# A change to a kernel

A Trainium2 kernel in raw Bass. Each change is traced through the code before it is run; then its result is given, and at the end why.

## The inputs

From the reference program:

~~~python
D_MODEL = 1024
BATCH = 1
SEQ = 128
DEPTH = 1
DEC_BATCH = 1
DEC_SEQ = 512
PAST_LEN = 128
GRID_W = 64
N_HEADS = 4
D_QK = 64
D_V = 128
ATTN_W = N_HEADS * D_V
CONV_W = D_MODEL - ATTN_W
CONV_K = 3
IN_W = 3 * ATTN_W + 3 * CONV_W
N_GROUPS = 4
EXP_PER_GROUP = 4
N_EXPERTS = N_GROUPS * EXP_PER_GROUP
TOP_K = 2
D_EXPERT = 512
ROPE_BASE = 10000.0
Q_BLOCK = 128
EPS = 1e-6
kernel_name = "hymba_diffattn_shortconv_hiermoe_dit_step"
_drawn_inputs = setup_inputs
def setup_inputs(seed: int = 0) -> dict:
    key = jax.random.key(seed)
    ks = jax.random.split(key, 26)
    def nrm(k, shape, s):
        return jax.random.normal(k, shape, jnp.float32) * s
    D = D_MODEL
    return {
        "x_prompt": nrm(ks[0], (BATCH, SEQ, D), 1.0),
        "x_sample": nrm(ks[1], (DEC_BATCH, DEC_SEQ, D), 1.0),
        "cache_k": nrm(ks[2], (DEC_BATCH, DEPTH, N_HEADS, PAST_LEN, 2 * D_QK), 1.0),
        "cache_v": nrm(ks[3], (DEC_BATCH, DEPTH, N_HEADS, PAST_LEN, D_V), 1.0),
        "c": nrm(ks[4], (DEC_BATCH, D), 1.0),
        "c_ctx": nrm(ks[5], (D,), 1.0),
        "w_mod": nrm(ks[6], (DEPTH, D, 6 * D), 0.5 * D ** -0.5),
        "b_mod": nrm(ks[7], (DEPTH, 6 * D), 0.02),
        "g_pre1": 1.0 + nrm(ks[8], (DEPTH, D), 0.02),
        "g_post1": 1.0 + nrm(ks[9], (DEPTH, D), 0.02),
        "g_pre2": 1.0 + nrm(ks[10], (DEPTH, D), 0.02),
        "g_post2": 1.0 + nrm(ks[11], (DEPTH, D), 0.02),
        "w_in": nrm(ks[12], (DEPTH, D, IN_W), D ** -0.5),
        "conv_w": nrm(ks[13], (DEPTH, CONV_K, CONV_W), CONV_K ** -0.5),
        "lambda_q1": nrm(ks[14], (DEPTH, D_QK), 0.1),
        "lambda_k1": nrm(ks[15], (DEPTH, D_QK), 0.1),
        "lambda_q2": nrm(ks[16], (DEPTH, D_QK), 0.1),
        "lambda_k2": nrm(ks[17], (DEPTH, D_QK), 0.1),
        "subln_g": 1.0 + nrm(ks[18], (DEPTH, D_V), 0.02),
        "w_o": nrm(ks[19], (DEPTH, D, D), D ** -0.5),
        "w_router_group": nrm(ks[20], (DEPTH, D, N_GROUPS), D ** -0.5),
        "w_router_expert": nrm(ks[21], (DEPTH, D, N_EXPERTS), D ** -0.5),
        "w_exp_gate": nrm(ks[22], (DEPTH, N_EXPERTS, D, D_EXPERT), D ** -0.5),
        "w_exp_up": nrm(ks[23], (DEPTH, N_EXPERTS, D, D_EXPERT), D ** -0.5),
        "w_exp_down": nrm(ks[24], (DEPTH, N_EXPERTS, D_EXPERT, D), D_EXPERT ** -0.5),
    }
def setup_inputs(seed=0):
    import zlib
    import numpy as np
    out = dict(_drawn_inputs(seed))
    spreads = {}
    factors = {'g_post2': 23.811, 'lambda_q1': 10.934}
    for name, (base, spread) in spreads.items():
        noise = np.random.default_rng([zlib.crc32(name.encode()), seed]).standard_normal(out[name].shape)
        drawn = base * np.exp(spread * noise) if base else spread * noise
        out[name] = __import__('jax').numpy.asarray(drawn.astype(out[name].dtype))
    for name, factor in factors.items():
        out[name] = (out[name] * factor).astype(out[name].dtype)
    return out
~~~

## The kernel

This version passes the check below. Parts that the changes do not touch are left out, as marked.

~~~python
import itertools
import math
from contextlib import ExitStack
import concourse.bass as bass
from concourse import mybir
F32 = mybir.dt.float32
F32R = mybir.dt.float32r
I32 = mybir.dt.int32
U32 = mybir.dt.uint32
ALU = mybir.AluOpType
ACT = mybir.ActivationFunctionType
AX = mybir.AxisListType.X
P = 128
D = 1024
KC = D // P
L_LAT, L_CTX, L_PAST = 512, 128, 128
TB = (L_LAT + L_CTX) // P
# ... lines 18 to 21 left out
N = 512
# ... lines 23 to 27 left out
N_MOD, N_IN, N_O = 6 * D // N, 3, 2
MOD_EARLY = 4
# ... lines 30 to 39 left out
def build(nc, a):
# ... lines 41 to 46 left out
    mod_d = nc.dram_tensor("mod_rows", [2, 6 * D], F32).ap()
    h2_d = nc.dram_tensor("token_rows", [TOK, D], F32).ap()
    os_d = nc.dram_tensor("expert_rows", [XS_TILES * P, D], F32).ap()
    ctx = ExitStack()
    with ctx:
        def sb(name, shape, dt=F32):
            return ctx.enter_context(nc.sbuf_tensor(name, shape, dt))
        def sem(name):
            return ctx.enter_context(nc.semaphore(name))
        raw = sb("raw_ring", [P, RAW, QUARTER])
        spl = sb("split_ring", [P, SPLIT, 2, QUARTER], F32R)
        hs = sb("split_rows", [P, 2, KC * TOK], F32R)
        condz = sb("cond_columns", [P, KC, 32])
        sel = sb("row_sums", [P, 2])
        x = sb("x_rows", [P, TB, D])
        catT_mem = sb("catT_mem", [P, KC * TOK])
        qkv = sb("qkv_mem", [P, 8 * D + 512])
        work = sb("work", [P, 2048])
        ident = sb("ident", [P, P])
        ones = sb("ones", [P, P])
        tri = sb("tri", [P, P])
        small = sb("small", [P, 256])
        lists = sb("token_lists", [P, 28], U32)
        rows_now = sb("rows_now", [P, 4], U32)
        steer = sb("steer", [1, 32], I32)
        iota = sb("iota_consts", [P, 64])
        wr = sb("router_weights", [P, KC, GROUPS + NEXP])
        ps = ctx.enter_context(nc.psum_tensor("ps", [P, 8, N], F32))
        psf = ps[:, :, :].rearrange("p b n -> p (b n)")
        xf = x[:, :, :].rearrange("p b d -> p (b d)")
        hS = hs[:, :, :].rearrange("p c (k t) -> p c k t", k=KC)
        cS = hs[:, :, :].rearrange("p c (b k t) -> p c b k t", b=TB, k=KC)
        catT = catT_mem[:, :].rearrange("p (b k t) -> p b k t", b=TB, k=KC)
        h2 = catT_mem[:, :].rearrange("p (b d) -> p b d", b=TB)
        rope = catT_mem[:, 3584:4096].rearrange("p (b c d) -> p b c d", b=4, c=2)
        ck = catT_mem[:, 3072:3584].rearrange("p (h d) -> p h d", h=H)
        qT = qkv[:, 0:H * TOK].rearrange("p (b h t) -> p b h t", b=TB, h=H)
        kT = qkv[:, 2560:2560 + H * 768].rearrange("p (h t) -> p h t", h=H)
        V = qkv[:, 5632:5632 + 6 * N].rearrange("p (b n) -> p b n", b=6)
        def col(i, n=1):
            return small[:, i:i + n]
        gpre1 = col(16, 8)
        convw = col(24, 12).rearrange("p (t c) -> p t c", t=3)
        subg = col(36)
        lamq = col(37, 2)
        A1 = col(40, 16).rearrange("p (c k) -> p c k", c=2)
        B1 = col(56, 16).rearrange("p (c k) -> p c k", c=2)
        ssq, rt, rstd = col(84, 5), col(89, 5), col(94, 5)
        lamp = col(99)
        nlam = col(100)
        epsc = col(101)
        lamw = col(102, 4)
        gate = col(106, 10).rearrange("p (j b) -> p j b", j=2)
        nm = col(116, 4).rearrange("p (u c) -> p u c", c=2)
        r2, tco = col(120, 2), col(122, 2)
        em, vv, fr = col(124, 4), col(128, 4), col(132, 4)
        rto = col(136, 4)
        ss2, rt2, rs2 = col(140, 5), col(145, 5), col(150, 5)
        ss3, rt3, rs3 = col(155, 5), col(160, 5), col(165, 5)
        ss4, rt4, rs4 = col(170, 5), col(175, 5), col(186, 5)
        sm = col(192, 40).rearrange("p (u c) -> p u c", c=2)
        oss = col(232, 20)
        logit = sb("logits", [P, TB, GROUPS + NEXP])
        rawl = [sem(f"raw_loaded{i}") for i in range(MOE_RAW)]
        early = [sem(f"early_loaded{i}") for i in range(8)]
        x_in = [sem(f"x_in{b}") for b in range(TB)]
        x_again = [sem(f"x_again{b}") for b in range(TB)]
        S = {n: sem(n) for n in ("yg1 mod_v list_mm lists_in list_ready early_ready dn_last last_rows y_mm cv_hi cv_lo "
            "stage_in cond_in vec_tr rope_in ck_in cv_in wr_in "
            "hi lo cond_rows cond_tr cond_cols sel_ready zero_pads bmod_in hf_lat hf_ctx cat_hi cat_lo xT_lo aT_lo consts rms1 xn_ready "
            "lam_prod lam_mm lam_cp lam_exp "
            "mod_q mod_ev mod_sum mod_row col_mm a1_ready modst0 modst1 modout0 modout1 h_tr h_trc hT_lat hT_ctx "
            "z_mm roped v_done qk_tr qkT conv_mm conv_c conv_u conv_y cache_out "
            "s_mm neg_max exp0 exp1 p_ready p_tr pt_act pv_mm o_evac o_var o_root o_norm o_tr o_cat "
            "gate1_in scale2_in shift2_in gate2_in "
            "wo_mm wo_ev x2s rt2s rt3s h2s h2_tr h2T_ev lg_mm "
            "count_in first_oh first_half oh_ready cum_mm steer_ready zero_src zeroed h2_out list_col "
            "xs_in0 xs_in1 xs_tr xT_act g_mm u_mm sil act_a a_tr aT_ev dn_mm o_act os_out0 os_out1 "
            "ysq yrt yout y_dma dve_chain act_chain pool_chain").split()}
        def quarters(kind, c, lo=0, hi=4):
# ... lines 127 to 138 stand in the diff
            SPLITS[10 + i] = quarters("conv", 0, i, i + 1)
        STEP_SPLITS = {}
        for u, item, lo, hi in ((0, ("conv", 1), 0, 2), (1, ("conv", 1), 2, 4), (2, ("conv", 2), 0, 2), (3, ("conv", 2), 2, 3),
                                (4, ("conv", 2), 3, 4), (5, ("conv", 3), 0, 2), (6, ("conv", 3), 2, 3), (7, ("conv", 3), 3, 4),
                                (8, ("o", 0), 0, 2), (9, ("o", 0), 2, 3), (10, ("o", 0), 3, 4), (11, ("o", 1), 0, 2),
                                (12, ("o", 1), 2, 4)):
            STEP_SPLITS[u] = quarters(*item, lo, hi)
        ring = quarters("in", 0)
        for g in range(2, 3 * TB):
            ring += half(HALVES[g]) if g in HALVES else []
            ring += SPLITS.get(g, [])
            ring += [("mod", c, r) for c, r in ROWS.get(g, ())]
        for u in range(13):
            ring += STEP_SPLITS[u]
        at_ring = {item: q for q, item in enumerate(ring)}
        split_order = ([("in", c) for c in range(N_IN)] + [("conv", c) for c in range(4)] + [("o", c) for c in range(N_O)])
        place = {item: n for n, item in enumerate(split_order)}
        PRE_Q = len(ring)
        PRE_S = 4 * len(split_order)
        assert PRE_Q == PRE_S + 4 * (N_MOD - MOD_EARLY) and PRE_Q % RAW == 0
        raw_count, raw_value = [0] * RAW, []
        for q in range(PRE_Q):
            raw_count[q % RAW] += 48 if ring[q][0] == "conv" else 16
            raw_value.append(raw_count[q % RAW])
        def weight(n, k, c, lo=0, hi=N):
            o = (k % 2) * N
            return spl[:, (4 * n + k // 2) % SPLIT, c, o + lo:o + hi]
        def conv_weight(n, k, c, part):
            o = (k % 2) * 3 * P + part * P
            return spl[:, (4 * n + k // 2) % SPLIT, c, o:o + P]
        bias_early = catT_mem[:, 0:MOD_EARLY * N]
        rows_early = [catT_mem[:, 2048:2560], catT_mem[:, 2560:3072]]
        junk = catT_mem[:, 4096:5120]
        rows_late = [xf[:, 0:512], xf[:, 512:1024]]
        norm_of = {4: "g_post1", 5: "g_post1", 8: "g_pre2", 9: "g_pre2", 10: "g_post2", 11: "g_post2"}
        crow = work[0:2 * KC, 0:P]
        vrow = work[0:23, P:2 * P]
# ... lines 176 to 184 stand in the diff
            r = 3072 + 512 * (c % 2)
            return xf[0:2, s:s + 512], xf[0:2, s + 512:s + 1024], xf[0:2, r:r + 512]
        MODST = {}
        cnt = [0, 0]
        for c in range(MOD_EARLY, N_MOD):
            cnt[c % 2] += 32 if c in norm_of else 16
            MODST[c] = cnt[c % 2]
        UNITS = [(h, i) for i in range(TB) for h in range(H)]
        LAST = len(UNITS) - 1
        SC = (0, 1024)
        pt_ps = psf[:, 2048:2688]
        o_ps = ps[:, 5, 128:256]
        CONV_BANK = 6
        WO_BANK = (6, 6, 6, 0, 2)
        p_mem = [xf[:, 0:640], xf[:, 640:1280]]
        e2_mem = xf[:, 1280:1920]
        pt_mem = xf[:, 1920:2560]
        o_rows = xf[:, 2560:3072].rearrange("p (h d) -> p h d", h=H)
        def keys_of(u):
            return KEYS if BLOCKS[UNITS[u][1]] < CTX else L_CTX
        CONV = [(g, k) for g in range(12) for k in range(KC)]
        WO = [(i, j, k) for i in range(TB) for j in range(N_O) for k in range(0, KC, 2)]
        Cst = work[:, 0:TOK]
        CU = work[:, 656:656 + TOK + 4]
        CUl, CUc = CU[:, 0:EDGE], CU[:, EDGE:TOK + 4]
        taps = work[:, 0:TOK + 2]
        zero_rows = work[:, 1536:2048]
        def two(ap, o, step):
            return ap[:, o:o + 2 * step].rearrange("p (b t) -> p b t", b=2)[:, :, 0:P]
        gate1 = work[:, 0:2048].rearrange("p (c d) -> p c d", c=2)
        scale2, shift2 = raw[:, 0:2, :], raw[:, 2:4, :]
        gate2 = qkv[:, 4096:6144].rearrange("p (c d) -> p c d", c=2)
        h2T = [qkv[:, 6144:7168], qkv[:, 7168:8192]]
        def lin(tile, a, b):
            i, c = tile
            return a * c + b if i is None else i * (2 * a) + (a * c + b)
        def pos(tile, j, r):
            return 12 * tile[1] - 4 + 4 * j + r + (4 if tile[0] is None and tile[1] == 0 else 0)
        def moe_split_slot(tile, j, r):
            return (PRE_S + pos(tile, j, r)) % SPLIT
        def moe_raw(tile, j, r):
            n = pos(tile, j, r) % MOE_RAW
            if n < 4:
                return qkv[:, 2048 + 1024 * n:3072 + 1024 * n]
            if n < 8:
                return raw[:, n - 4, :]
            o = (0, 1024, 6144, 7168)[n - 8]
            return qkv[:, o:o + 1024]
        def moe_sem(tile, j, r):
            n = pos(tile, j, r) % MOE_RAW
            return rawl[n - 4] if 4 <= n < 8 else rawl[RAW + (n if n < 4 else n - 4)]
        def moe_lo(tile, j, r):
            n = PRE_S + pos(tile, j, r) + 1
            return n if tile[0] is None else tile[0] * 24 + n
        def moe_loaded(tile, j, r):
            n = pos(tile, j, r)
            v = (raw_count[n % MOE_RAW - 4] if 4 <= n % MOE_RAW < 8 else 0) + 16 * (n // MOE_RAW + 1)
            return v if tile[0] is None else tile[0] * 32 + v
        xtile = [catT_mem[:, 0:1024], catT_mem[:, 1024:2048]]
        ostage = [catT_mem[:, 2048:3072], catT_mem[:, 3072:4096]]
        act_rows = qkv[:, 8192:8704]
        xS = hs[:, :, 0:1024].rearrange("p c (k t) -> p c k t", k=KC)
        aS = hs[:, :, 1024:1536].rearrange("p c (k t) -> p c k t", k=4)
        sil = work[:, 640:1152]
        last_g = work[:, 1408:2048]
        last_cols = small[:, 0:4]
        last_gate = small[:, 4:5]
        last_place = small[:, 5:10]
        LISTS = XS_TILES - 1
        tokid = iota[:, 16:26]
        tokid1 = iota[:, 26:36]
        list_oh = hs[:, 0, 1536:2816].rearrange("p (m s) -> p m s", m=2 * TB)
        list_val = hs[:, 1, 1536:1836].rearrange("p (m t) -> p m t", m=2 * TB)
        list_ps = ps[:, 7, 256:286]
        early_idx = sb("early_slots", [P, 2, TB], U32)
        LAST_BANKS = (0, 2, 6, 4, 0)
        ZERO_ROW = 2 * MAX_PAIRS * P
        oneh = work[:, 0:640].rearrange("p (b s) -> p b s", b=TB)
        count = condz[:, :, :].rearrange("p k c -> p (k c)")[:, 0:P]
        gathered = [sem(f"gathered{b}") for b in range(TB)]
# ... lines 265 to 284 left out
        def _(sp):
# ... lines 286 to 296 left out
            def quarter_free(q):
                kind, c, r = ring[q]
                if kind == "mod" and c in BY_ROWS:
                    sp.wait_ge(S["mod_v"], 4 * BY_ROWS.index(c) + r + 1)
                elif kind == "mod":
                    sp.wait_ge(S["mod_q"], 4 * (MOD_EARLY + BY_MM.index(c)) + r + 1)
# ... lines 303 to 331 left out
            sp.wait_ge(S["modout0"], 16 * (N_MOD - MOD_EARLY) // 2)
            sp.wait_ge(S["modout1"], 16 * (N_MOD - MOD_EARLY) // 2)
# ... lines 334 to 348 left out
            def expert_quarters(tile, j, src, e):
                for r in range(4):
                    out = moe_raw(tile, j, r)
                    n = pos(tile, j, r)
                    if tile[0] is None and n < MOE_RAW:
                        if n == 4:
                            sp.wait_ge(S["h2s"], TB)
                        elif n == 10:
# ... lines 357 to 396 left out
        def _(pool):
# ... lines 398 to 431 left out
            stage_mod(MOD_EARLY)
            stage_mod(MOD_EARLY + 1)
            for c in range(MOD_EARLY, N_MOD):
                pool.wait_ge(S["mod_row"], c - MOD_EARLY + 1)
                pool.dma_start(mod_d[:, c * N:(c + 1) * N], mod_mem(c)[2]).then_inc(S[f"modout{c % 2}"], 16)
                if c + 2 < N_MOD:
                    stage_mod(c + 2)
            pool.wait_ge(S["mod_q"], 4 * (MOD_EARLY + len(BY_MM)))
            pool.wait_ge(S["mod_v"], 4 * len(BY_ROWS))
# ... lines 441 to 445 left out
            pool.wait_ge(S["roped"], 2 * TB)
# ... lines 447 to 490 left out
        def _(act):
# ... lines 492 to 505 left out
            act.dma_start(bias_early[0:2, :], a["b_mod"][:, 0:MOD_EARLY * N].broadcast_to([2, MOD_EARLY * N])).then_inc(S["bmod_in"], 16)
# ... lines 507 to 549 left out
            def mod_rows_out(c):
                n = BY_MM.index(c)
                act.wait_ge(S["mod_q"], 4 * (MOD_EARLY + n + 1))
                if n >= 2:
                    act.wait_ge(S["mod_sum"], BY_MM[n - 2] - MOD_EARLY + 1)
# ... lines 555 to 567 left out
            for g in range(3, 3 * TB):
                if g >= 2 * TB + 1:
                    v_out(g - 2 * TB - 1)
                if SUM_AT.get(g) in BY_MM:
                    mod_rows_out(SUM_AT[g])
# ... lines 573 to 575 left out
                elif g == 5:
                    q_out(2)
                    q_out(3)
                elif g == 6:
                    q_out(4)
                elif 7 <= g <= 12:
# ... lines 582 to 584 left out
                if g == 2 * TB:
                    act.wait_ge(S["roped"], 2 * TB)
# ... lines 587 to 663 left out
            def split_expert(tile, j, quarters=range(4)):
                for r in quarters:
                    if tile[0] is None and tile[1] == 0:
                        act.wait_ge(S["wo_mm"], TB)
                    elif tile[0] is None and j < 2:
# ... lines 669 to 674 left out
            for u in range(LAST + 1):
# ... lines 676 to 679 left out
                elif u == 17:
# ... lines 681 to 688 left out
                elif u == 17:
                    mixer_root(1)
                elif u == 15:
                    x2_square(0)
                elif u == 18:
# ... lines 694 to 698 left out
                elif u == 12:
                    conv_hi(1)
                    conv_hi(2)
                elif u == 13:
                    conv_hi(3)
                elif u == 14:
# ... lines 705 to 710 left out
                elif u == 16:
# ... lines 712 to 801 left out
        def _(dve):
# ... lines 803 to 887 left out
            def rope_rows(g):
# ... lines 889 to 893 left out
                if b == CTX:
                    nc.vector.tensor_copy(qr(g), src).then_inc(S["roped"], 1)
                    return
                if g >= 1:
                    dve.wait_ge(S["roped"], g)
# ... lines 899 to 913 left out
                tt(qr(g), t1, t2, ALU.add).then_inc(S["roped"], 1)
            def mod_row(c):
                brow, grow, row = mod_mem(c)
                dve.wait_ge(S["mod_sum"], c - MOD_EARLY + 1)
                dve.wait_ge(S[f"modst{c % 2}"], MODST[c])
                if c >= MOD_EARLY + 2:
                    dve.wait_ge(S[f"modout{c % 2}"], 16 * ((c - MOD_EARLY) // 2))
                src = ps[0:2, mod_bank(c), :]
                if c in norm_of:
                    link(tt(row, src, brow, ALU.add))
                    one = 1.0 if c in (8, 9) else 0.0
                    stt(row, row, one, grow, ALU.add, ALU.mult).then_inc(S["mod_row"], 1)
                else:
                    tt(row, src, brow, ALU.add).then_inc(S["mod_row"], 1)
            def mod_rows_add(c, r):
                q = at_ring["mod", c, r]
                dve.wait_ge(rawl[q % RAW], raw_value[q])
                for k in (2 * r, 2 * r + 1):
                    w = raw[:, q % RAW, (k % 2) * N:(k % 2 + 1) * N]
                    for z, total in enumerate(sums_of_rows(c)):
                        s = condz[:, k, z:z + 1]
                        ins = ts(total, w, s, None, ALU.mult) if k == 0 else stt(total, w, s, total, ALU.mult, ALU.add)
                        if k % 2 and z:
                            ins.then_inc(S["mod_v"], 1)
                            dve.wait_ge(S["mod_v"], 4 * BY_ROWS.index(c) + r + 1)
# ... lines 939 to 941 left out
            for g in range(3, 3 * TB):
# ... lines 943 to 945 left out
                elif g == 4:
                    rope_rows(2)
                    rope_rows(3)
                elif g <= 2 * TB:
                    rope_rows(g - 1)
                if g - 1 in SUM_AT:
                    mod_row(SUM_AT[g - 1])
                for item in SPLITS.get(g, ()):
                    split_lo(item)
                for c, r in ROWS.get(g, ()):
                    mod_rows_add(c, r)
            mod_row(SUM_AT[3 * TB - 1])
# ... lines 958 to 1034 left out
            for u in range(LAST + 1):
# ... lines 1036 to 1038 left out
                elif u < 12 and u % 3 == 2:
# ... lines 1040 to 1052 left out
                elif u == 12:
                    conv_lo(1)
                    conv_lo(2)
                elif u == 13:
                    conv_lo(3)
                    cat_lo(2)
                elif u == 14:
# ... lines 1060 to 1064 left out
                elif u == 15:
                    second_norm(0)
                elif u == 16:
                    cat_lo(3)
                elif u == 17:
                    mixer_add(1)
                elif u == 18:
# ... lines 1072 to 1205 left out
            found, token = rw["cmp"][:, 0:LISTS], rw["cmp"][:, 32:31 + LISTS]
            link(nc.vector.memset(lists[:, :], 0))
            dve.wait_ge(S["list_mm"], 1)
            link(nc.vector.tensor_copy(found, list_ps[:, 0:LISTS]))
            link(tt(token, found[:, 0:LISTS - 1], found[:, 1:LISTS], ALU.subtract))
            nc.vector.tensor_copy(lists[:, 1:LISTS], token).then_inc(S["list_ready"], 1)
            link(nc.vector.tensor_copy(last_cols, list_ps[:, LISTS:LISTS + 4]))
            xT_lo((None, 0), (1,))
            split_lo_moe((None, 0), 1)
            split_lo_moe((None, 1), 0)
            gated((None, 0))
            xT_lo((None, 1))
            link(ts(rw["in"], mask, 4096.0, None, ALU.mult))
            link(tt(rw["in"], rw["in"], rw["sl"], ALU.add))
            link(ts(rw["in"], rw["in"], float(ZERO_ROW), None, ALU.min))
            link(nc.vector.tensor_copy(early_idx[:, :, :], rw["in"].rearrange("p (j b) -> p j b", j=2)))
            link(tt(last_gate, last_cols[:, 1:2], last_cols[:, 2:3], ALU.add))
            link(ts(last_place, iota[:, 0:TB], -float(P), last_cols[:, 0:1], ALU.mult, ALU.add))
            for b in range(TB):
                ins = ts(last_g[:, b * P:(b + 1) * P], count, last_place[:, b:b + 1], last_gate, ALU.is_equal, ALU.mult)
            ins.then_inc(S["early_ready"], 1)
            expert_tile((None, 1))
            later = dve.value_load(steer[0:1, 30:31], min_val=NEXP // 2 - 1, max_val=MAX_PAIRS - 1)
            with dve.Fori(0, later) as i:
                expert_tile((i, 2))
                expert_tile((i, 3))
            split_lo_moe((later, 2), 0)
            aT_lo((later, 1))
            dve.wait_ge(S["gate2_in"], 32)
            later_out = dve.value_load(steer[0:1, 31:32], min_val=NEXP // 2, max_val=MAX_PAIRS)
            dve.wait_ge(S["os_out1"], 16 * later_out)
            def row_sum(b):
                dve.wait_ge(S["yg1"], b + 1)
                stt(yg(b, 0), yg(b, 0), gate[:, 0, b:b + 1], yg(b, 1), ALU.mult, ALU.add).then_inc(S["ysq"], 1)
            def last_half(h):
                dve.wait_ge(S["dn_last"], h + 1)
                nc.vector.tensor_copy(last_out[:, h * N:(h + 1) * N], ps[:, 5 + h, :]).then_inc(S["last_rows"], 1)
            def row_out(b):
                c = 1 if b == CTX else 0
                y = psf[:, LAST_BANKS[b] * N:LAST_BANKS[b] * N + D]
                dve.wait_ge(S["yrt"], b + 1)
                link(nc.vector.reciprocal(rs4[:, b:b + 1], rt4[:, b:b + 1]))
                link(stt(yg(b, 0), y, rs4[:, b:b + 1], gate2[:, c, :], ALU.mult, ALU.mult))
                tt(yg(b, 1), yg(b, 0), x[:, b, :], ALU.add).then_inc(S["yout"], 1)
            last_half(0)
            last_half(1)
            row_sum(0)
            row_sum(1)
            for b in range(TB):
                if b + 2 < TB:
                    row_sum(b + 2)
                row_out(b)
        @block.tensor
        def _(pe):
            mm = nc.tensor.matmul
            def part_ready(n, k):
                if k % 2 == 0:
                    pe.wait_ge(S["lo"], 4 * n + k // 2 + 1)
            PASSES = ((0, 0), (0, 1), (1, 0))
            def mod_early(n):
                if n >= 2:
                    pe.wait_ge(S["a1_ready"], 1)
                for k in range(KC):
                    if n == 1 and k == 4:
                        mod_cols(0)
                    j = 4 * n + k // 2
                    if k % 2 == 0:
                        pe.wait_ge(early[j % 8], 16 * (j // 8 + 1))
                    g = 32 * (k % 4)
                    ins = mm(ps[g:g + 32, 4 + n % 2, :], condz[:, k, :], early_slot(j)[:, (k % 2) * N:(k % 2 + 1) * N],
                             start=(k < 4), stop=(k >= 4))
                    if k % 2:
                        ins.then_inc(S["mod_q"], 1)
            def mod_cols(n):
                pe.wait_ge(S["mod_ev"], n + 1)
                for j in range(4):
                    ins = mm(ps[:, 4 + n % 2, 2 * j:2 * j + 2], rows_early[n % 2][:, j * P:(j + 1) * P], sel[:, :], start=True, stop=True)
                ins.then_inc(S["col_mm"], 1)
            def mod_half(h):
                c, s = MOD_EARLY + h // 2, h % 2
                if s == 0:
                    if c == MOD_EARLY:
                        pe.wait_ge(S["hf_ctx"], KC)
                    elif c == MOD_EARLY + 1:
                        pe.wait_ge(S["roped"], 1)
                    else:
                        pe.wait_ge(S["mod_row"], BY_MM[BY_MM.index(c) - 2] - MOD_EARLY + 1)
                for j in range(4):
                    k = 4 * s + j
                    q = at_ring["mod", c, k // 2]
                    if k % 2 == 0:
                        pe.wait_ge(rawl[q % RAW], raw_value[q])
                    ins = mm(ps[32 * j:32 * j + 32, mod_bank(c), :], condz[:, k, :], raw[:, q % RAW, (k % 2) * N:(k % 2 + 1) * N],
                             start=(s == 0), stop=(s == 1))
                    if k % 2:
                        ins.then_inc(S["mod_q"], 1)
            def mod_sums(c):
                out = ps[0:2, mod_bank(c), :]
# ... lines 1304 to 1313 stand in the diff
                    return
                n = BY_MM.index(c)
                pe.wait_ge(S["mod_ev"], MOD_EARLY + n + 1)
                mm(out, sel[:, :], rows_late[n % 2], start=True, stop=True).then_inc(S["mod_sum"], 1)
            def ctx_transposes(f):
                if f == 0:
                    pe.wait_ge(S["xn_ready"], TB)
                else:
                    pe.wait_ge(S["hf_ctx"], 4)
                for j in range(4):
                    k = 4 * f + j
                    ins = nc.tensor.transpose(ps[:, 2, j * P:(j + 1) * P], x[:, CTX, k * P:(k + 1) * P], ident[:, :])
                ins.then_inc(S["h_trc"], 1)
            def h_transposes(k):
                if k >= 2:
                    pe.wait_ge(S["hf_lat"], k - 1)
                for b in range(4):
                    ins = nc.tensor.transpose(ps[:, k % 2, b * P:(b + 1) * P], x[:, b, k * P:(k + 1) * P], ident[:, :])
                ins.then_inc(S["h_tr"], 1)
            def z_first(k):
                n = place["in", 0]
                pe.wait_ge(S["hT_ctx"], k + 1)
                part_ready(n, k)
                for g, bank in enumerate((3, 6, 7)):
                    for s, m in PASSES:
                        ins = mm(ps[:, bank, :], hS[:, s, k, g * P:(g + 1) * P], weight(n, k, m),
                                 start=(k == 0 and s + m == 0), stop=(k == KC - 1 and s == 1))
                    if k == KC - 1:
                        ins.then_inc(S["z_mm"], 1)
            pe.wait_ge(S["consts"], 8)
            pe.wait_ge(S["cond_rows"], 1)
            nc.tensor.transpose(ps[:, 7, 0:2 * KC], crow, ident[0:2 * KC, 0:2 * KC]).then_inc(S["cond_tr"], 1)
            pe.wait_ge(S["stage_in"], 16 * 7)
            nc.tensor.transpose(ps[:, 6, 0:23], vrow, ident[0:23, 0:23]).then_inc(S["vec_tr"], 1)
            pe.wait_ge(S["cond_cols"], 1)
            pe.wait_ge(S["sel_ready"], 1)
            mod_early(0)
            ctx_transposes(0)
            h_transposes(0)
            h_transposes(1)
            mod_early(1)
            pe.wait_ge(S["lam_prod"], 1)
            mm(ps[:, 6, 0:1], ones[0:DQ, :], lamp[0:DQ, :], start=True, stop=True)
            mm(ps[:, 3, 0:1], ones[DQ:P, :], lamp[DQ:P, :], start=True, stop=True).then_inc(S["lam_mm"], 1)
            mod_cols(1)
            h_transposes(2)
            pe.wait_ge(S["lam_cp"], 2)
            z_first(0)
            h_transposes(3)
            z_first(1)
            mod_early(2)
            z_first(2)
            mod_early(3)
            z_first(3)
            mod_cols(2)
            mod_cols(3)
            ctx_transposes(1)
            h_transposes(4)
            h_transposes(5)
            h_transposes(6)
            z_first(4)
            h_transposes(7)
            z_first(5)
            z_first(6)
            z_first(7)
            def transpose_rows(g):
                pe.wait_ge(S["roped"], g + 1)
                if g >= 2:
                    pe.wait_ge(S["qkT"], g - 1)
                for h in range(H):
                    ins = nc.tensor.transpose(ps[:, 4 + g % 2, h * P:(h + 1) * P], qr(g)[:, h * P:(h + 1) * P], ident[:, :])
                ins.then_inc(S["qk_tr"], 1)
            def transpose_cached():
                pe.wait_ge(S["ck_in"], 16)
                pe.wait_ge(S["qkT"], 2 * TB - 1)
                for h in range(H):
                    ins = nc.tensor.transpose(ps[:, 4, h * P:(h + 1) * P], ck[:, h, :], ident[:, :])
                ins.then_inc(S["qk_tr"], 1)
            def z_rows(g):
                part, b = g // TB, g % TB
                n = place["in", part]
                if 5 <= g < 2 * TB + 2:
                    pe.wait_ge(S["roped"], g - 1)
                elif g >= 2 * TB + 2:
                    pe.wait_ge(S["v_done"], g - 2 * TB - 1)
                for k in range(KC):
                    part_ready(n, k)
                    for s, m in PASSES:
                        ins = mm(ps[:, g % 2, :], hS[:, s, k, b * P:(b + 1) * P], weight(n, k, m),
                                 start=(k == 0 and s + m == 0), stop=(k == KC - 1 and s == 1))
# ... lines 1404 to 1410 stand in the diff
                if g == 3:
                    transpose_rows(0)
                    transpose_rows(1)
                elif g == 4:
                    transpose_rows(2)
                    transpose_rows(3)
                elif g <= 2 * TB:
                    transpose_rows(g - 1)
                elif g == 2 * TB + 1:
                    transpose_cached()
            pe.wait_ge(S["v_done"], TB)
            pe.wait_ge(S["qkT"], 2 * TB + 1)
            pe.wait_ge(S["cv_in"], 16)
            def conv_chunk(g, k):
                cb, j = g // 3, g % 3
                n, part = place["conv", cb], (1, 2, 0)[j]
                if k == 0 and g == 0:
                    pe.wait_ge(S["roped"], 3)
                elif k == 0:
                    pe.wait_ge(*((S["conv_y"], 2 * cb), (S["conv_c"], cb + 1), (S["conv_u"], 2 * cb + 2))[j])
                part_ready(n, k)
                for s, m in PASSES:
                    w = conv_weight(n, k, s, part)
                    ends = dict(start=(k == 0 and s + m == 0), stop=(k == KC - 1 and s == 1))
                    mm(ps[:, CONV_BANK, 0:LOW], w, hS[:, m, k, 0:LOW], **ends)
                    ins = mm(ps[:, CONV_BANK + 1, 0:HIGH], w, hS[:, m, k, LOW:TOK], **ends)
                if k == KC - 1:
                    ins.then_inc(S["conv_mm"], 1)
            def wo_chunk(i, j, k):
                b, banks = BLOCKS[i], WO_BANK[i]
                if j == 0 and k == KC // 2:
                    pe.wait_ge(S["cv_lo"], i + 1)
                if j == 0 and k == 0:
                    pe.wait_ge(S["cat_lo"], i + 1)
                    if 1 <= i <= 2:
                        pe.wait_ge(S["wo_ev"], i)
                pe.wait_ge(S["lo"], 4 * place["o", j] + k // 2 + 1)
                for kk in (k, k + 1):
                    for s, m in PASSES:
                        ins = mm(ps[:, banks + j, :], cS[:, s, b, kk, :], weight(place["o", j], kk, m),
                                 start=(kk == 0 and s + m == 0), stop=(kk == KC - 1 and s == 1))
                if j == 1 and k == KC - 2:
                    ins.then_inc(S["wo_mm"], 1)
            def scores(u):
                h, i = UNITS[u]
                b = BLOCKS[i]
                if u >= 1:
                    pe.wait_ge(S["exp0"], u)
                    pe.wait_ge(S["exp1"], u)
                else:
                    pe.wait_ge(S["mod_row"], N_MOD - MOD_EARLY)
                qa, qb = qT[0:DQ, b, h, :], qT[DQ:P, b, h, :]
                ka, kb = kT[0:DQ, h, :], kT[DQ:P, h, :]
                if b < CTX:
                    mm(psf[:, 0:512], qa, ka[:, 0:512], start=True, stop=True)
                    mm(psf[:, 1024:1536], qb, kb[:, 0:512], start=True, stop=True)
                    mm(psf[:, 512:640], qa, ka[:, 512:640], start=True, stop=True).then_inc(S["s_mm"], 1)
                    mm(psf[:, 1536:1664], qb, kb[:, 512:640], start=True, stop=True).then_inc(S["s_mm"], 1)
                else:
                    mm(psf[:, 0:P], qa, ka[:, KEYS:KEYS + P], start=True, stop=True).then_inc(S["s_mm"], 1)
                    mm(psf[:, 1024:1024 + P], qb, kb[:, KEYS:KEYS + P], start=True, stop=True).then_inc(S["s_mm"], 1)
            def p_transposes(u):
                i = UNITS[u][1]
                pe.wait_ge(S["p_ready"], u + 1)
                if u >= 1:
                    pe.wait_ge(S["o_evac"], u)
                if u % H == 1 and i >= 1:
                    pe.wait_ge(S["o_cat"], i)
                for j in range(keys_of(u) // P):
                    ins = nc.tensor.transpose(pt_ps[:, j * P:(j + 1) * P], p_mem[u % 2][:, j * P:(j + 1) * P], ident[:, :])
                ins.then_inc(S["p_tr"], 1)
            def pv(u):
                h, i = UNITS[u]
                pe.wait_ge(S["pt_act"], u + 1)
                nb = keys_of(u) // P
                for j in range(nb):
                    kb = j if BLOCKS[i] < CTX else 5
                    ins = mm(o_ps, pt_mem[:, j * P:(j + 1) * P], V[:, kb, h * P:(h + 1) * P], start=(j == 0), stop=(j == nb - 1))
                ins.then_inc(S["pv_mm"], 1)
            def o_transposes(i):
                pe.wait_ge(S["o_norm"], i + 1)
                pe.wait_ge(S["pt_act"], min(H * (i + 1), LAST) + 1)
                for h in range(H):
                    ins = nc.tensor.transpose(pt_ps[:, h * P:(h + 1) * P], o_rows[:, h, :], ident[:, :])
                ins.then_inc(S["o_tr"], 1)
            conv, wo = iter(CONV), iter(WO)
            def conv_next(n):
                for g, k in itertools.islice(conv, n):
                    conv_chunk(g, k)
# ... lines 1500 to 1508 stand in the diff
                p_transposes(u)
                if u < 11:
                    conv_next(3)
                elif u >= 12:
                    wo_next(1)
                pv(u)
                if u % H == 0 and u > 0:
                    o_transposes(u // H - 1)
                if u < 11:
                    conv_next(5)
                elif u == 11:
                    wo_next(3)
                else:
                    wo_next(1 if u in (13, 16, 19) else 2)
            def row_transposes(i):
                b = BLOCKS[i]
                pe.wait_ge(S["h2s"], i + 1)
                if i >= 1:
                    pe.wait_ge(S["h2T_ev"], i)
                for k in range(KC):
                    ins = nc.tensor.transpose(psf[:, 3072 + k * P:3072 + (k + 1) * P], h2[:, b, k * P:(k + 1) * P], ident[:, :])
                ins.then_inc(S["h2_tr"], 1)
            def logits(i):
                b = BLOCKS[i]
                pe.wait_ge(S["h2T_ev"], i + 1)
                for k in range(KC):
                    ins = mm(ps[:, 5, b * 20:(b + 1) * 20], h2T[i % 2][:, k * P:(k + 1) * P], wr[:, k, :], start=(k == 0), stop=(k == KC - 1))
                ins.then_inc(S["lg_mm"], 1)
            wo_next(2)
            o_transposes(TB - 1)
            wo_next(6)
            pe.wait_ge(S["wr_in"], 32)
            pe.wait_ge(S["o_cat"], TB)
            pe.wait_ge(S["x2s"], 3)
            row_transposes(0)
            wo_next(2)
            logits(0)
            row_transposes(1)
            wo_next(2)
            logits(1)
            row_transposes(2)
            wo_next(4)
            logits(2)
            def keep_busy(n, bank=7):
                for _ in range(n):
                    mm(ps[:, bank, 0:P], ident[:, :], ident[:, :], start=True, stop=True)
            row_transposes(3)
            keep_busy(5, 4)
            logits(3)
            keep_busy(11, 4)
            row_transposes(4)
            keep_busy(5, 4)
            logits(4)
            keep_busy(22)
            pe.wait_ge(S["oh_ready"], 1)
            mm(ps[:, 4, 0:96], tri[:, :], rw["A"], start=True, stop=False)
            for j in range(1, TB + 1):
                ins = mm(ps[:, 4, 16 * j:96], ones[:, :], rw["A"][:, 0:96 - 16 * j], start=False, stop=(j == TB))
            ins.then_inc(S["cum_mm"], 1)
            def x_transposes(tile):
                p = tile[1] % 2
                i, c = tile
                n = 16 * ((c + 1) // 2)
                pe.wait_ge(S[f"xs_in{p}"], n if i is None else 16 * i + n)
                for k in range(KC):
                    ins = nc.tensor.transpose(ps[:, 2 + k // 4, (k % 4) * P:(k % 4 + 1) * P], xtile[p][:, k * P:(k + 1) * P], ident[:, :])
                ins.then_inc(S["xs_tr"], 1)
            def token_lists():
                pe.wait_ge(S["lists_in"], 1)
                for m in range(2 * TB):
                    ins = mm(list_ps, list_oh[:, m, :], list_val[:, m, :], start=(m == 0), stop=(m == 2 * TB - 1))
                ins.then_inc(S["list_mm"], 1)
            def gate_up(tile):
                for j in range(2):
                    for k in range(KC):
                        if j == 0 and k % 4 == 0:
                            pe.wait_ge(S["xT_lo"], lin(tile, 2, k // 4 + 1))
                        if k % 2 == 0:
                            pe.wait_ge(S["lo"], moe_lo(tile, j, k // 2))
                        slot = moe_split_slot(tile, j, k // 2)
# ... lines 1589 to 1700 left out
~~~

## The check

Each version is built for the chip and then run in the instruction-level simulator with its race detector on. The run must end, and the outputs must be finite and agree with the reference within bounds. A version can fail by a data race, a semaphore race, a deadlock, NaN or inf, wrong values, a read of memory that it has not written, or a refusal by the build. The simulator fills memory that was never written with NaN and refuses most reads of bytes that still belong to an earlier tile. The race detector takes semaphore waits and drains, with what follows from them, as order. Queue order serves between TensorE's matmuls and transposes, except in the row-tile case below; on another engine it does not order a compute instruction's write after an earlier compute instruction's read, whatever the distance. It also counts as data races, when nothing orders them, two engines on one PSUM bank and 32-partition quadrant, reads included; two matmuls from different row tiles of one tiling mode into one bank and quadrant; and two Pool instructions in which different Q7 cores both read or both write the same 16 partitions, the cores being counted from each operand's start partition. A wait on an engine's compute instruction covers its earlier compute instructions. Most reads of SBUF or PSUM bytes last written under another tensor's name are refused, padding included.

## Change 1, to the kernel above

~~~diff
--- before.py
+++ after.py
@@ -127,12 +127,12 @@
             return [(kind, c, r) for r in range(lo, hi)]
         def half(h):
             return quarters("mod", MOD_EARLY + h // 2, 2 * (h % 2), 2 * (h % 2) + 2)
-        BY_ROWS = (6, 9, 11)
+        BY_ROWS = (5, 7, 9, 11)
         BY_MM = tuple(c for c in range(MOD_EARLY, N_MOD) if c not in BY_ROWS)
-        HALVES = {3: 0, 4: 1, 5: 2, 6: 3, 7: 6, 8: 7, 9: 8, 10: 9, 11: 12, 12: 13}
-        ROWS = {4: ((6, 0),), 5: ((6, 1),), 6: ((6, 2),), 7: ((6, 3),), 8: ((9, 0),), 9: ((9, 1),), 10: ((9, 2),),
-                11: ((9, 3), (11, 0)), 12: ((11, 1),), 13: ((11, 2), (11, 3))}
-        SUM_AT = {5: 4, 7: 5, 8: 6, 9: 7, 11: 8, 12: 9, 13: 10, 14: 11}
+        HALVES = {3: 0, 4: 1, 6: 4, 7: 5, 8: 8, 9: 9, 10: 12, 11: 13}
+        ROWS = {3: ((5, 0),), 4: ((5, 1),), 5: ((5, 2), (5, 3)), 6: ((7, 0),), 7: ((7, 1),), 8: ((7, 2), (7, 3)), 9: ((9, 0),),
+                10: ((9, 1),), 11: ((9, 2), (9, 3)), 12: ((11, 0), (11, 1)), 13: ((11, 2), (11, 3))}
+        SUM_AT = {5: 4, 6: 5, 8: 6, 9: 7, 10: 8, 12: 9, 13: 10, 14: 11}
         SPLITS = {2: quarters("in", 1, 0, 1), 3: quarters("in", 1, 1, 3), 4: quarters("in", 1, 3, 4)}
         for i in range(4):
             SPLITS[5 + i] = quarters("in", 2, i, i + 1)
@@ -176,9 +176,9 @@
         def early_slot(j):
             return qkv[:, (j % 8) * D:(j % 8 + 1) * D]
         def mod_bank(c):
-            return {6: 6, 9: 7, 11: 3}[c] if c in BY_ROWS else 2 + BY_MM.index(c) % 2
+            return {5: 6, 7: 7, 9: 6, 11: 3}[c] if c in BY_ROWS else 2 + BY_MM.index(c) % 2
         def sums_of_rows(c):
-            o = 1024 * BY_ROWS.index(c)
+            o = (0, 1024, 2048, 4096)[BY_ROWS.index(c)]
             return [catT_mem[:, o + 512 * z:o + 512 * (z + 1)] for z in range(2)]
         def mod_mem(c):
             s = 1024 + 1024 * (c % 2)
@@ -1304,10 +1304,9 @@
                 if c in BY_ROWS:
                     n = BY_ROWS.index(c)
                     pe.wait_ge(S["mod_v"], 4 * (n + 1))
-                    if n < 2:
-                        pe.wait_ge(S["roped"], 3)
-                    else:
-                        pe.wait_ge(S["mod_row"], BY_MM[3] - MOD_EARLY + 1)
+                    pe.wait_ge(S["roped"], 3)
+                    if n >= 2:
+                        pe.wait_ge(S["mod_row"], (5, 8)[n - 2] - MOD_EARLY + 1)
                     one, two_sums = iota[:, 36:39], sums_of_rows(c)
                     mm(out, one[:, 1:3], two_sums[0], start=True, stop=False)
                     mm(out, one[:, 0:2], two_sums[1], start=False, stop=True).then_inc(S["mod_sum"], 1)
@@ -1404,7 +1403,7 @@
                 ins.then_inc(S["z_mm"], 1)
             for g in range(3, 3 * TB):
                 z_rows(g)
-                if g in SUM_AT:
+                if g in SUM_AT and g < 3 * TB - 1:
                     mod_sums(SUM_AT[g])
                 if g in HALVES:
                     mod_half(HALVES[g])
@@ -1500,9 +1499,11 @@
             def wo_next(n):
                 for i, j, k in itertools.islice(wo, n):
                     wo_chunk(i, j, k)
+            conv_next(4)
+            mod_sums(N_MOD - 1)
             conv_next(3)
             scores(0)
-            conv_next(5)
+            conv_next(1)
             for u in range(LAST + 1):
                 if u < LAST:
                     scores(u + 1)
~~~

### Trace

1. The hunks in order, alteration only.
 - Hunk 1: `BY_ROWS` goes from (6, 9, 11) to (5, 7, 9, 11). `HALVES`, `ROWS` and `SUM_AT` are rescheduled. They touch the `raw` ring order, `mod_q`, `mod_v` and `mod_sum`.
 - Hunk 2: `mod_bank` becomes {5: 6, 7: 7, 9: 6, 11: 3} for row chunks. `sums_of_rows` uses offsets 0, 1024, 2048 and 4096 of `catT_mem`.
 - Hunk 3: `mod_sums` for row chunks always waits `roped` 3, and waits `mod_row` from n = 2.
 - Hunk 4: `mod_sums(SUM_AT[14])` leaves the `z_rows` loop.
 - Hunk 5: `mod_sums(N_MOD - 1)` enters between conv chunks, and the split 3 + 5 becomes 4 + 3 + 1.

2. Constants and ring totals. `N_MOD` = 6 * 1024 / 512 = 12 and `MOD_EARLY` = 4, so the late chunks are 4 to 11. `BY_MM` is now (4, 6, 8, 10); before it was (4, 5, 7, 8, 10). `HALVES` values 0, 1, 4, 5, 8, 9, 12, 13 give chunks 4, 4, 6, 6, 8, 8, 10, 10, two quarters each, so 16 quarters. `ROWS` lists (5, 0..3), (7, 0..3), (9, 0..3), (11, 0..3), another 16. Non-mod quarters are 4 for each of 9 items, so 36. `PRE_Q` is 68 and `PRE_S + 4 * 8` is 68, as before. The assert on the sum holds, and `PRE_Q % RAW` is unchanged. Every `at_ring` key used by the two kinds exists.

3. `sums_of_rows`. Chunk 5 takes columns 0:1024, chunk 7 takes 1024:2048, chunk 9 takes 2048:3072, and chunk 11 takes 4096:5120. `catT_mem` has KC * TOK = 8 * 640 = 5120 columns, so the last ends exactly at the edge. The first write is now at g = 3, over `bias_early[:, 0:1024]`. Does an early bias read still overlap it? Those are the biases of chunks 0 and 1. `mod_cols(1)` waits `mod_ev` 2, and that sits far ahead of `z_rows(3)` on TensorE. The evacuation lines themselves and the waits of DVE at g = 3 are left out, so this point is not closed, though no printed line shows a conflict. The 4096 region is named `junk`; its users are left out too.

4. DVE accumulation for chunk 5. `mod_rows_add(5, r)` waits `rawl[q % RAW]` at `raw_value[q]`, with q taken from `at_ring`. The ring and the DVE loop both walk g with `SPLITS` before `ROWS`. `if k % 2 and z` gives one increment per quarter, so `mod_v` reaches 4 after (5, 3) at g = 5. `mod_sums(5)` at g = 6 waits `4 * (0 + 1)` = 4. These counts agree.

5. TensorE at g = 3 and 4. `mod_half(0)` has c = 4, s = 0 and waits `hf_ctx` KC. `mod_half(1)` has s = 1 and no such wait. Eight chunks k raise `mod_q` by 4, from 16 (mod_early, 4 per chunk for 4 chunks) to 20. At g = 5 `mod_sums(4)` waits `mod_ev` 4 + 0 + 1 = 5 and raises `mod_sum` to 1. DVE at g = 6 runs `mod_row(4)`, since `g - 1 in SUM_AT`, and `mod_row` becomes 1.

6. TensorE at g = 6. The loop body runs `z_rows(6)`, then `mod_sums(5)` into bank 6 (`mod_sum` to 2), then `mod_half(4)`. In `mod_half(4)`, c = 4 + 4 // 2 = 6 and s = 0. The unchanged branch is:
 `elif c == MOD_EARLY + 1: pe.wait_ge(S["roped"], 1)`
 `else: pe.wait_ge(S["mod_row"], BY_MM[BY_MM.index(c) - 2] - MOD_EARLY + 1)`
 Before the change the second element of `BY_MM` was 5 = MOD_EARLY + 1 and took the middle branch; the first to take the last branch was 7, at index 2. Now the second element is 6, which is not MOD_EARLY + 1. `BY_MM.index(6)` is 1, so the subscript is -1, and Python gives `BY_MM[-1]` = 10 without an error. The wait is `mod_row` >= 10 - 4 + 1 = 7.

7. Can `mod_row` reach 7 without TensorE passing this point? The printed increments are in DVE `mod_row(c)`, one per call in either branch, for c = 4, 5, 6 and so on by `SUM_AT`. Pool's `pool.wait_ge(S["mod_row"], c - MOD_EARLY + 1)` counts the same way, one per chunk. The third call, c = 6, waits `mod_sum` >= 3. That increment comes from `mod_sums(6)`, issued on TensorE at g = 8, behind the blocked wait at g = 6. `mod_row` therefore stops at 2 and `mod_sum` at 2. Besides, ACT's `mod_rows_out(6)` waits `mod_q` 4 * (4 + 1 + 1) = 24, whose increments are made by `mod_half(4)` and `mod_half(5)` themselves. The cycle is TensorE waits DVE, DVE waits TensorE. It depends on no timing.

8. Does anything before that stop the run in another way? Bank 6 for `mod_sums(5)`: `z_first` put block 2 there (`enumerate((3, 6, 7))`), and the TensorE wait `roped` 3 covers the three reads of g = 0, 1, 2 by DVE's `rope_rows`. Bank 2 for chunk 4 is read by the `mod_ev` path and by `mod_row(4)`; its next writer in this set is chunk 8, at g = 8, never reached. `mod_row(5)` uses `mod_mem(5)` and `MODST[5]`, which depend only on c and `norm_of`, not on the new tuples. `sums_of_rows(5)` is read by TensorE after `mod_v` 4. No earlier printed conflict appears.

9. The other new places, briefly. `(5, 8)[n - 2]`: chunk 9 waits `mod_row` 2, which is chunk 5's read of bank 6; chunk 11 waits 5, chunk 8's, and in-order DVE calls then cover chunk 6's read of bank 3. Chunk 10's use of bank 3 is another matter: `mod_row(10)` makes the count 7, while `mod_sums(11)` waits only for 5. Unless an unseen wait orders it, chunk 11's write to bank 3 could meet DVE's read for chunk 10. The TensorE wait for `mod_v` 16 is helped by DVE order only as far as g = 13, whereas `mod_row(10)` is called at g = 14. That is a possible race, but it lies behind the block of step 6. The conv split still sums to 8 chunks ahead of the `u` loop.

10. Weighing. The negative subscript in `mod_half` makes TensorE wait at g = 6 for a `mod_row` count that needs its own later work; it is met on every schedule. The bank 3 hazard is later and unreachable. The bias overlap in step 3 is the only earlier place left open, and no printed line shows it unordered. The forecast is that the kernel stops for ever at `mod_half(4)`.

Verdict before the run: it deadlocks (chance of passing: 2 in 100).

### Result

The version deadlocked.

~~~text
DeadlockException: Deadlock detected!
simulate(): machine quiescent with 11 timeline(s) still parked — deadlock:
  Core 0: ACT waits for PE, PE waits for DVE, DVE waits for ACT.
  The program has branches, so an instruction said to be still to come may never run.
  Core 0: ACT is stuck at I-937 (TensorCopy, kernel.py:563): qk_tr (Sem186) is 5 and must be >= 6. PE I-3487 (Matmult, kernel.py:1383) would add 1, but comes 9 instructions after I-3476, where PE is stuck; 5 more instructions would add to it.
  Core 0: PE is stuck at I-3476 (EventSemaphore, just before kernel.py:1298): mod_row (Sem172) is 2 and must be >= 7. DVE I-2034 (TensorTensor, kernel.py:927) would add 1, but comes 28 instructions after I-1985, where DVE is stuck; 5 more instructions would add to it.
  Core 0: DVE is stuck at I-1985 (TensorTensor, kernel.py:829): hi (Sem148) is 10 and must be >= 11. ACT I-940 (TensorCopy, kernel.py:523) would add 1, but comes 2 instructions after I-937, where ACT is stuck; 73 more instructions would add to it.
  Core 0: SP is stuck at I-120 (DMACopy, k
~~~

## Trying a fix

Step 6 found it: PE is stuck before line 1298 on `mod_row` 7, value 2. Chunk 6 needs `roped` 1 for bank 3. Two bank waits share the slip: step 9's chunk 11 needs chunk 10's row; `conv_chunk(0, 0)` needs chunk 9's read of bank 6 finished.

~~~diff
--- before.py
+++ after.py
@@ -1287,5 +1287,5 @@
                     if c == MOD_EARLY:
                         pe.wait_ge(S["hf_ctx"], KC)
-                    elif c == MOD_EARLY + 1:
+                    elif c == BY_MM[1]:
                         pe.wait_ge(S["roped"], 1)
                     else:
@@ -1307,5 +1307,5 @@
                     pe.wait_ge(S["roped"], 3)
                     if n >= 2:
-                        pe.wait_ge(S["mod_row"], (5, 8)[n - 2] - MOD_EARLY + 1)
+                        pe.wait_ge(S["mod_row"], (5, 10)[n - 2] - MOD_EARLY + 1)
                     one, two_sums = iota[:, 36:39], sums_of_rows(c)
                     mm(out, one[:, 1:3], two_sums[0], start=True, stop=False)
@@ -1426,4 +1426,5 @@
                 if k == 0 and g == 0:
                     pe.wait_ge(S["roped"], 3)
+                    pe.wait_ge(S["mod_row"], 9 - MOD_EARLY + 1)
                 elif k == 0:
                     pe.wait_ge(*((S["conv_y"], 2 * cb), (S["conv_c"], cb + 1), (S["conv_u"], 2 * cb + 2))[j])
~~~

Chunk 6 now waits for DVE's read of bank 3, and chunks 8 and 10 wait for `mod_row` 1 and 3, both reachable. The waits for 6 and 7 need `mod_sums(9)` and `mod_sums(10)`, issued earlier. Two risks rest on left-out lines: early readers of `catT_mem`, and whether `cv_in`, awaited before `mod_sums(11)`, itself needs `mod_row` 8. The repair is more likely than not to pass. Chance of passing: 62 in 100.

The patched version passed the check.

The run confirms that the program ends and agrees with the reference; the patched version was not run on a chip. The patch cures the stop and keeps the change. The try says that the two bank waits "share the slip"; they are missing or stale orders on a bank, not negative subscripts, and the deadlock did not come from them. The waits for `mod_row` 6 and 7 were not tested alone, so their need rests on reading the code and not on a run. One wait for 7 ahead of `conv_next(4)` could serve for both. The `roped` 3 beside the wait for 6 is now redundant.

## Why change 1 failed

The deciding rule is the code's own count, Python's negative subscript, together with in-order engine streams: a wait must not need an increment that depends on later work of the waiting engine. Before the change, chunk 5 stood at index 1 of `BY_MM` and was also `MOD_EARLY + 1`, so the literal test protected the subscript. A chip would hang too: the debugging-hangs page of the Trainium skill names unsatisfiable semaphore waits as a cause of a hang.

The trace in hindsight. The forecast was right, and step 6 decided it. Step 7 names a shorter cycle, "TensorE waits DVE, DVE waits TensorE"; the message has three engines. Its need for `mod_sums(6)` remains true but is not the first wait. Step 9's "bank 3 could meet DVE's read for chunk 10" stands by recount; that race was not run. Step 8 is false in "put block 2 there": bank 6 is second in `(3, 6, 7)`, so it holds g = 1, block 1; the `roped` 3 wait covers its read all the same. Step 9 missed that the printed waits ahead of the first `conv_chunk` do not cover chunk 9's read of bank 6, the `CONV_BANK`: `roped` 3 is early, and the `lo` count for its first quarter is reached at g = 10, while DVE calls `mod_row(9)` at g = 13. Before the change `mod_sums(11)` came first, and its wait for `mod_v` 12 followed that call. Whether a left-out line orders it through `v_done`, `qkT` or `cv_in` cannot be seen, and that was not run either. Step 3 rested on left-out lines; the patched version ran to the end without a fault there.

To carry over. When a change alters the members or the order of a tuple that other code indexes, recompute every branch that names a member by value and every subscript such as `index(c) - 2`, above all for the first members, since a negative one wraps silently.
